# A change to a kernel

A Trainium2 kernel in raw Bass. Each change is traced through the code before it is run; then its result is given, and at the end why.

## The inputs

From the reference program:

~~~python
D_MODEL = 1024
BATCH = 1
SEQ = 512
DEPTH = 2
CHUNK = 64
N_MIXERS = 2
N_A_LAYERS = (DEPTH + 1) // 2
N_B_LAYERS = DEPTH // 2
SGU_CHUNK = 2 * CHUNK
SGU_HALF = D_MODEL
SGU_GROUPS = 16
SGU_GROUP_DIM = SGU_HALF // SGU_GROUPS
RWKV_HEAD_DIM = 64
RWKV_HEADS = D_MODEL // RWKV_HEAD_DIM
DECAY_LORA = 64
AAA_LORA = 64
GATE_LORA = 160
GN_EPS = 64e-5
N_SHIFT_MIX = 6
FFN_DIM = 2816
CONV_WIDTH = 3
RMS_EPS = 1e-6
GRID_W = 64
NORM_EPS = 1e-6
NA_HEADS = 8
NA_HEAD_DIM = 64
NA_WIDTH = NA_HEADS * NA_HEAD_DIM
NA_KH_MAX = 8
NA_KW = 16
SSD_D_INNER = D_MODEL
SSD_HEAD_DIM = 64
SSD_HEADS = SSD_D_INNER // SSD_HEAD_DIM
SSD_GROUPS = 4
SSD_STATE = 128
SSD_CONV = 4
SSD_CHUNK = 128
SSD_CONV_DIM = SSD_D_INNER + 2 * SSD_GROUPS * SSD_STATE
DT_MIN = 0.001
DT_MAX = 0.1
EVEN_SPLITS = [NA_WIDTH, 2 * NA_WIDTH, 3 * NA_WIDTH,
               3 * NA_WIDTH + SSD_D_INNER,
               3 * NA_WIDTH + SSD_D_INNER + SSD_CONV_DIM]
EVEN_MIX_WIDTH = NA_WIDTH + SSD_D_INNER
def setup_inputs(seed=0):
    out = dict(first_inputs(seed))
    for name, value in second_inputs(seed + 1).items():
        if name != "x":
            out[name + "_2"] = value
    return out
def setup_inputs(seed=0):
    import zlib
    import numpy as np
    out = dict(_drawn_inputs(seed))
    spreads = {}
    factors = {'sgu_g_v': 3.076,
     'rwkv_w1': 8.0,
     'rwkv_w2': 8.0,
     'rwkv_a1': 8.0,
     'rwkv_a2': 8.0,
     'rwkv_ln_b': 4.823,
     'na_q_norm_2': 8.0,
     'na_k_norm_2': 8.0,
     'na_rel_bias_2': 8.0,
     'ssd_conv_b_2': 5.096,
     'ssd_D_2': 7.26,
     'ssd_out_norm_2': 3.558,
     'odd_mix_norm_2': 8.0,
     'gqa_q_norm_2': 8.0,
     'gqa_k_norm_2': 8.0,
     'ffn_norm_2': 3.324}
    for name, (base, spread) in spreads.items():
        noise = np.random.default_rng([zlib.crc32(name.encode()), seed]).standard_normal(out[name].shape)
        drawn = base * np.exp(spread * noise) if base else spread * noise
        out[name] = __import__('jax').numpy.asarray(drawn.astype(out[name].dtype))
    for name, factor in factors.items():
        out[name] = (out[name] * factor).astype(out[name].dtype)
    return out
~~~

## The kernel

This version passes the check below. Parts that the changes do not touch are left out, as marked.

~~~python
from contextlib import ExitStack, contextmanager
import numpy as np
import concourse.bass as bass
from concourse import mybir
F32 = mybir.dt.float32
F32R = mybir.dt.float32r
ACT = mybir.ActivationFunctionType
ALU = mybir.AluOpType
AX = mybir.AxisListType.X
P = 128
T = 512
D = 1024
KD = D // P
CH = 128
NCH = T // CH
FFN = 2816
KF = FFN // P
HD = 64
BLOCK = 32
NH = 16
# ... lines 21 to 32 left out
def places(parts):
    at, out = 0, {}
    for name, n in parts:
        out[name] = at
        at += n
    return out, at
CONST_AT, CONST_COLS = places(CONST_PARTS)
VECTOR_AT, VECTOR_COLS = places(VECTOR_PARTS)
def build(nc, dram, out):
    with ExitStack() as whole:
        def sbuf(name, shape):
            return whole.enter_context(nc.sbuf_tensor(name, shape, F32))
        def alias(name, at, shape):
            return nc.alloc_sbuf_tensor_at(name, shape, F32R, offset=at)
# ... lines 47 to 66 left out
        psum = whole.enter_context(nc.psum_tensor("psum", [P, 8, T], F32))
# ... lines 68 to 111 left out
        def col(name, i=0, n=1, rows_=slice(0, P)):
# ... lines 113 to 124 left out
        ORDER = ["sgu_in", "sgu_out", "up0", "down0", "rwkv_k", "rwkv_r", "rwkv_v", "rwkv_o", "up1", "down1",
# ... lines 126 to 132 left out
        class Stream:
            def __init__(self, name):
# ... lines 135 to 137 left out
                self.first = first_unit[name]
# ... lines 139 to 167 left out
        def load_stream(sp, name):
            st = Stream(name)
            def body(g):
                for r in range(st.body):
                    if isinstance(g, int) and g == 0 and r < R:
                        continue
                    sp.wait_ge(unit_done, g * st.body + (st.first - R + r + 1))
                    load_unit(sp, st, g, r)
            loop(sp, st.groups, body)
            at = ORDER.index(name) + 1
            if at < len(ORDER):
                for r in range(R):
                    sp.wait_ge(unit_done, st.first + st.units - R + r + 1)
                    load_unit(sp, Stream(ORDER[at]), 0, r)
# ... lines 182 to 214 left out
        def products(pe, name, rhs, taken, ready=None, bank_free=None, after_first=None, after_unit=None, bank_of=None):
            st = Stream(name)
            def body(g):
                for r in range(st.body):
                    m, k0, nk, last = st.place(r)
                    tile = m
                    wait(pe, unit_low, g * st.body + (st.first + r + 1))
                    first = isinstance(g, int) and g == 0
                    if bank_of:
                        m = bank_of(g * st.tiles + m)
                    elif k0 == 0:
                        if first and bank_free:
                            bank_free(m)
                        wait(pe, taken, g * st.tiles + (m + 1 - st.tiles))
                    for k in range(nk):
                        if ready and first and tile == 0:
                            ready(k0 + k)
                        x_high, x_low = rhs(k0 + k)
                        blk = slice(k * P, (k + 1) * P)
# ... lines 234 to 241 left out
                    if first and r == 0 and after_first:
# ... lines 243 to 246 left out
        def split_high(act, st, g, r):
            nk = st.place(r % st.body)[2]
            n = g * st.body + (st.first + r)
            turn = g * (16 * st.body // R) + 16 * ((st.first + r) // R + 1)
# ... lines 251 to 253 left out
        def split_low(dve, st, g, r, ops=nc.vector):
            nk = st.place(r % st.body)[2]
            dve.wait_ge(unit_high, g * st.body + (st.first + r + 1))
            ops.tensor_tensor(ring_low[:, r % R, 0:nk * P], ring[:, r % R, 0:nk * P],
                                    high_r[:, r % HIGHS, 0:nk * P].bitcast(F32), ALU.subtract).then_inc(unit_low, 1)
        def split_and_read(eng, name, split, read=None, inputs=None, early=None, after_first=None, side=None):
            st = Stream(name)
            following = (ORDER + [None])[ORDER.index(name) + 1]
            def body(g):
                for r in range(st.body):
                    m, _, _, last = st.place(r)
                    done = lambda: eng.wait_ge(unit_done, g * st.body + (st.first + r + 1))
# ... lines 266 to 345 left out
        def norm(src, dst, n, sums_of, gain, scale, guard, guard_op, parts=None, squares_ready=False):
            with phase("squared", "summed", "guarded", "rooted", "inverted", "spread_done", "scaled", "high_done",
# ... lines 348 to 365 left out
                def _(pe):
                    for i in range(sums):
# ... lines 368 to 372 left out
                        else:
                            t = order[i]
                            nc.tensor.matmul(psum[strip(sums_of.strip_of(t)), 4, :], sums_of.gather(t), work[:, i % 4, :],
                                             start=sums_of.first(t), stop=sums_of.last(t, n)).then_inc(summed, 1)
# ... lines 377 to 411 left out
        def strip(q):
            return slice(q * 32, (q + 1) * 32)
        class Heads:
# ... lines 415 to 420 left out
            def first(i):
# ... lines 422 to 424 left out
            def spread(i):
                at = CONST_AT["head_strips"] + i // 4 * P
                return const[strip(i % 4), at:at + P]
        class Groups:
# ... lines 429 to 434 left out
            def first(i):
# ... lines 436 to 438 left out
            def spread(i):
                at = CONST_AT["ident"] + i // 2 * 32
                return const[strip(i // 2), at:at + 1].to_broadcast([32, P])
# ... lines 442 to 485 left out
        class ToEven(Handed):
            def __init__(self):
                super().__init__(XH, XL, lambda i: col("even_in_g", i))
            def squares(self, act, i, m, totalled, gain_squared, gain_used):
                first = isinstance(i, int) and i == 0
                if first:
                    act.wait_ge(totalled, 1)
                wait(act, gain_used, i - 2)
                nc.scalar.activation(square_sum[:, :] if first else arena[:, ZS + m % 2, :], tile_of(resid, i), ACT.Square,
# ... lines 495 to 629 left out
        def sgu():
# ... lines 631 to 645 left out
            with phase(*(f"x_loaded{i}" for i in range(KD)), "vec_loaded", "const_loaded", "ws_loaded", "squared", "added", "totalled",
                       "rooted", "inverted", "scaled", "taken", "v_squared", "v_summed", "gained", "v_turned", "v_kept",
                       "v_totalled", "v_guarded", "v_rooted", "v_inverted", "v_scaled", "v_scaled_pool", "masked", "mixed", "kept_act",
                       "kept_dve", "y_turned", "y_made", "y_high", "y_low", "y_low_pool") as \
                    (block, *x_loaded, vec_loaded, const_loaded, ws_loaded, squared, added, totalled,
                     rooted, inverted, scaled, taken, v_squared, v_summed, gained, v_turned, v_kept,
                     v_totalled, v_guarded, v_rooted, v_inverted, v_scaled, v_scaled_pool, masked, mixed, kept_act,
# ... lines 653 to 675 left out
                def _(pe):
# ... lines 677 to 683 left out
                    def mix(pair):
                        if pair == 0:
                            pe.wait_ge(masked, 1)
# ... lines 687 to 725 left out
                def _(pool):
                    pool.wait_ge(ws_loaded, 16)
                    pool.wait_ge(const_loaded, 16)
                    nc.gpsimd.tensor_tensor(wcv, wcv, con("le").unsqueeze(1).to_broadcast([P, NH, P]), ALU.mult).then_inc(masked, 1)
# ... lines 730 to 812 left out
                def _(dve):
                    def scale(n):
                        dve.wait_ge(unit_done, st.first + n + 1)
# ... lines 816 to 875 left out
            def ready(pe):
                def of(k):
# ... lines 878 to 881 left out
                return of
            feed_forward(0, after, two_parts(YH, U), None, ready, lambda pe: lambda m: pe.wait_ge(scaled, TILES - 3 + m))
        def rwkv():
            XN, XX, MX, RR, KK, VV, WW, AA = (8 * i for i in range(8))
            UNITS, BLOCKS = 4 * NCH, P // BLOCK
# ... lines 887 to 898 left out
            w2, a2 = flat(work[:, 0:2, :]), flat(work[:, 2:4, :])
            hidden_w, hidden_a, hidden_g, hidden_g_rest = rows[0:HD + 1, 0, :], rows[HD:P, 1, :], rows[:, 2, :], rows[0:32, 3, :]
            rates = whole_of(XX).rearrange("p (c f) -> p c f", c=NCH)
            chunk_in = small[:, 96:128].rearrange("p (i c) -> p i c", c=NCH)
            scl = small[:, 64:96].rearrange("p (i c) -> p i c", c=NCH)
            vt = whole_of(MX).rearrange("p (c f) -> p c f", c=NCH)
            yt = whole_of(VV).rearrange("p (c f) -> p c f", c=NCH)
            def heads(slot):
                return tile(slot).rearrange("p (h t) -> p h t", h=4)
            def kept(u, kind):
                return heads(XX + 3 if kind == N else (XX, XN)[u % 2] + kind - 1)
            carried = [heads(XN + 3 + b) for b in range(2)]
            solved = [shrink[:, :].rearrange("p (h t) -> p h t", h=4), heads(XN + 5)]
            def squares_of_blocks(x):
                return x.rearrange("p (a b) -> p a b", b=BLOCK)
            diagonal = [squares_of_blocks(flat(rows[:, 0:2, :])), squares_of_blocks(span(XX + 4, 2))]
            lower = [squares_of_blocks(span(WW, 2)), squares_of_blocks(span(XX + 6, 2))]
# ... lines 916 to 922 stand in the diff
                return (rows[:, 0, :], rows[:, 1, :]) if i < 4 else (tile(MX + 1), tile(MX + 3))
            def whole_w(i):
                return work[:, i, :] if i < 4 else tile(WW + i)
            def place(u):
                c, i0 = u % 8 // 2, 4 * (u // 8) + 2 * (u % 2)
                return c, slice(c * CH, (c + 1) * CH), i0
            def changes(u):
                return u % 8 < 6
            def changes_before(u):
                return 6 * (u // 8) + min(u % 8, 6)
            def additions_before(u):
                return 4 * (u // 8) + max(u % 8 - 2, 0)
            def quarter(b):
                return slice(b * BLOCK, (b + 1) * BLOCK)
            def score_operands(u, j, kind):
                c, cs, i0 = place(u)
                i, e = divmod(j, 2)
                ps = slice(e * HD, (e + 1) * HD)
                mine = arena[ps, (KK if kind in (AK, RK) else AA) + i0 + i, cs]
                other = arena[ps, RR + i0 + i, cs] if kind in (RB, RK) else whole_w(i0 + i)[ps, cs]
# ... lines 943 to 945 left out
            def by_heads(x, n):
                c = slice(0, NCH) if n == 0 else slice(n - 1, n)
                x = x.rearrange("p (c h) -> p c h", c=NCH)[:, c, 0:8] if n == 0 else x.rearrange("p (c h) -> p c h", c=NCH)[:, c, 8:16]
                return x
            def pieces(x, n):
                c, f = (slice(0, NCH), slice(0, T)) if n == 0 else (slice(n - 1, n), slice(T, 2 * T))
# ... lines 952 to 985 left out
            def mix(which, i, to):
                return nc.vector.scalar_tensor_tensor(out=to, in0=tile(XX + i), scalar=col("mu", i + which * KD), in1=tile(XN + i),
                                                      op0=ALU.mult, op1=ALU.add)
            with phase("lw1_loaded", "w2_loaded", "a2_loaded", "ones_row",
# ... lines 990 to 995 left out
                       "cleared", "scored", "masked", "spread_out", "carried_done", "carried_kept", "bk_turned", "bk_kept",
                       "z_done", "z_kept", "first_done", "first_kept", "round_done", "round_kept", "y_done", "y_kept",
# ... lines 998 to 1000 left out
                    (block, lw1_loaded, w2_loaded, a2_loaded, ones_row,
# ... lines 1002 to 1007 left out
                     cleared, scored, masked, spread_out, carried_done, carried_kept, bk_turned, bk_kept,
                     z_done, z_kept, first_done, first_kept, round_done, round_kept, y_done, y_kept,
# ... lines 1010 to 1013 left out
                def _(sp):
# ... lines 1015 to 1019 left out
                    sp.wait_ge(y_done, 8)
                    sp.wait_ge(spread_out, 8 * BLOCKS)
# ... lines 1022 to 1024 left out
                def _(pe):
# ... lines 1026 to 1028 left out
                    def gather(i):
                        pe.wait_ge(squared, i + 1)
                        nc.tensor.matmul(psum[strip(i % 4), 7, :], Heads.gather(i), inverse[:, i % 2, :], start=Heads.first(i),
                                         stop=Heads.last(i, KD)).then_inc(gathered, 1)
                    def low_rank(n):
# ... lines 1034 to 1037 left out
                        for at, m, to, x in ((0, 64, psum[0:HD, 4, :], 0), (64, 64, psum[HD:P, 4, :], 1),
                                             (128, 128, psum[:, 5, :], 2), (256, 32, psum[0:32, 6, :], 2)):
                            mm = nc.tensor.matmul(to, lw1[:, n, at:at + m], low_rank_in[x], start=(n == 0), stop=(n == KD - 1))
# ... lines 1041 to 1067 left out
                    def spread_and_sum(i):
# ... lines 1069 to 1072 left out
                        if i == 4:
                            pe.wait_ge(diagonal_kept, 4 * BLOCKS)
# ... lines 1075 to 1084 left out
                    def pair_of_units(n):
                        if n % 4 == 0:
                            pe.wait_ge(hats_done, n + 4)
                        if n % 4 >= 2:
                            pe.wait_ge(diagonal_kept, BLOCKS * (n - 1))
# ... lines 1090 to 1096 left out
                    def score(u, step):
                        if u == 0:
                            pe.wait_ge(diagonal_kept, 8 * BLOCKS)
                        elif u == 1:
                            pe.wait_ge(v_taken, 8)
                        else:
                            pe.wait_ge(masked, 4 * (u - 1) + 2 * step + 2)
                        for w, kind in enumerate(((N, RB), (AK, RK))[step]):
                            for j in range(4):
                                i, e = divmod(j, 2)
                                lhs, rhs = score_operands(u, j, kind)
                                at = (2 * w + i) * P
                                mm = nc.tensor.matmul(psum[:, score_bank(u, step) + e, at:at + P], lhs, rhs, start=True, stop=True)
# ... lines 1110 to 1131 left out
                    def token_products(name, x):
                        st = Stream(name)
                        for n in range(st.units):
                            half, kp = divmod(n, 4)
                            pe.wait_ge(unit_low, st.first + n + 1)
                            order = [(k, c) for c in range(NCH) for k in range(2)] if kp in (0, 3) else [(k, c) for k in range(2) for c in range(NCH)]
                            for k, c in order:
# ... lines 1139 to 1143 left out
                                    pe.wait_ge(v_taken, c + 1)
                                cs, ms = slice(c * CH, (c + 1) * CH), slice(k * T, (k + 1) * T)
                                x_high, x_low = x(2 * kp + k)
                                nc.tensor.matmul(psum[:, c, :], x_high[:, cs], high_r[:, n % HIGHS, ms], start=(kp == 0 and k == 0), stop=False)
                                nc.tensor.matmul(psum[:, c, :], x_low[:, cs], high_r[:, n % HIGHS, ms], start=False, stop=False)
                                mm = nc.tensor.matmul(psum[:, c, :], x_high[:, cs], ring_low[:, n % R, ms], start=False,
                                                      stop=(kp == 3 and k == 1))
                                if kp == 3 and k == 1 and c < NCH - 1:
                                    mm.then_inc(v_done, 1)
                            mm.then_inc(unit_done, 1)
                            with_v(n)
                    products(pe, "rwkv_k", two_parts(RR, VV), k_taken,
                             lambda k: pe.wait_ge(k_low_pool, k + 1) if k < ON_POOL else pe.wait_ge(k_low, k + 1 - ON_POOL), after_unit=with_k)
                    products(pe, "rwkv_r", two_parts(MX, WW), r_taken, lambda k: pe.wait_ge(r_low, k + 1),
                             lambda m: pe.wait_ge(k_taken, 5 + m), after_unit=with_r)
                    token_products("rwkv_v", two_parts(VV, XN))
                    def values(u, j, n=1):
# ... lines 1161 to 1175 stand in the diff
                        if u:
                            pe.wait_ge(round_kept, 3 * u)
                        else:
                            pe.wait_ge(v_taken, 8)
                        if c:
                            pe.wait_ge(s_kept, 2 * changes_before(u - 1))
                        for j in range(4):
                            if c and j % 2 == 0:
                                nc.tensor.matmul(psum[:, 5, j * HD:(j + 2) * HD], whole_w(i0 + j // 2)[:, cs],
                                                 state[:, i0 + j // 2, :], start=True, stop=False)
                            mm = nc.tensor.matmul(psum[:, 5, j * HD:(j + 1) * HD], kept(u, AK)[:, j, :],
                                                  values(u, j), start=(c == 0), stop=(c == 0 or j % 2 == 1))
                        mm.then_inc(z_done, 1)
# ... lines 1189 to 1196 stand in the diff
                            pe.wait_ge(round_kept, 3 * u + n)
# ... lines 1198 to 1207 stand in the diff
                        if not changes(u):
                            return
                        if u:
                            pe.wait_ge(s_kept, 2 * changes_before(u))
                        else:
                            pe.wait_ge(masked, 4)
                        for w, slot in enumerate((AA, KK)):
                            for i in range(2):
                                tr = nc.tensor.transpose(psum[:, 6, (2 * w + i) * P:(2 * w + i + 1) * P],
                                                         arena[:, slot + i0 + i, cs], con("ident"))
                        tr.then_inc(bk_turned, 1)
                    def bonus_sums(h):
                        pe.wait_ge(paired, KD)
                        pe.wait_ge(post_loaded, 16)
                        for i in range(KD):
                            q = i % 4
                            nc.tensor.matmul(psum[q * 32:(q + 1) * 32, 7, HALF:2 * HALF], r_k_heads[:, i * 32:(i + 1) * 32],
# ... lines 1225 to 1229 left out
                    def gate(n):
                        if n == 0:
                            pe.wait_ge(g2_loaded, 16)
                            pe.wait_ge(masked, 4 * UNITS)
# ... lines 1234 to 1236 left out
                    def gate_rest(m):
                        pe.wait_ge(rest_spread, 3)
                        for n in range(m, m + 4):
                            q = slice(n % 4 * 32, n % 4 * 32 + 32)
# ... lines 1241 to 1255 left out
                    def output(u):
                        c, cs, i0 = place(u)
                        pe.wait_ge(round_kept, 3 * u + 3)
                        pe.wait_ge(masked, 4 * u + 4)
# ... lines 1260 to 1265 left out
                        for j in range(4):
# ... lines 1267 to 1270 left out
                            nc.tensor.matmul(o, kept(u, RB)[:, j, :], corrected[u % 2][:, j * HD:(j + 1) * HD],
# ... lines 1272 to 1274 left out
                        mm.then_inc(y_done, 1)
                    def change(u):
                        if not changes(u):
                            return
                        pe.wait_ge(bk_kept, changes_before(u) + 1)
                        pe.wait_ge(round_kept, 3 * u + 3)
                        for i in range(2):
                            o = psum[:, 6, i * P:(i + 1) * P]
                            nc.tensor.matmul(o, bk[:, i * P:(i + 1) * P], corrected[u % 2][:, i * P:(i + 1) * P], start=True, stop=False)
                            mm = nc.tensor.matmul(o, bk[:, (2 + i) * P:(3 + i) * P], values(u, 2 * i, 2), start=False, stop=True)
                        mm.then_inc(s_done, 1)
                    carry(0)
                    for u in range(UNITS):
                        more = u + 1 < UNITS
                        corrections_in(u)
                        if u:
                            output(u - 1)
                        solve_blocks(u)
                        if u:
                            change(u - 1)
                        if more:
                            score(u + 1, 0)
                        else:
                            gate(0)
                            gate(1)
                        round_of(u, 0)
                        if more:
                            score(u + 1, 1)
                        else:
                            gate(2)
                        round_of(u, 1)
                        if not more:
# ... lines 1307 to 1316 stand in the diff
                        turn_output(i)
                    for n in range(4, KD):
                        gate(n)
                    gate_rest(4)
                    for i in range(4, KD):
                        turn_output(i)
                @block.scalar
                def _(act):
                    nc.scalar.activation(inverse[:, 1, :], resid[:, KD - 1, :], ACT.Square).then_inc(last_squared, 1)
                    act.wait_ge(totalled, 1)
                    nc.scalar.activation(inverse[:, 0, :], psum[:, 4, :], ACT.Ln, bias=con("eps", 1), scale=1.0 / D).then_inc(rooted, 1)
                    act.wait_ge(rooted, 1)
                    nc.scalar.activation(inverse[:, 0, :], inverse[:, 0, :], ACT.Exp, scale=-0.5).then_inc(inverted, 1)
                    def k_part_high(i):
                        act.wait_ge(k_mixed, i + 1)
                        nc.scalar.activation(rounded(RR)[:, i, :], tile(VV + i), ACT.Copy).then_inc(k_high, 1)
                    act.wait_ge(share_ready, 1)
# ... lines 1334 to 1385 left out
                    def keep_diagonal(n):
                        act.wait_ge(pair_scored, n + 1)
                        for b in range(BLOCKS):
                            to = diagonal[n // 4][quarter(b), 8 * (n % 4):8 * (n % 4) + 8, :]
                            src = psum[quarter(b), 4 + 2 * (n % 2):6 + 2 * (n % 2), :].rearrange("p e (k t) -> p e k t", k=4)
                            nc.scalar.activation(to.rearrange("p (k e) t -> p e k t", e=2), src[:, :, :, quarter(b)],
# ... lines 1392 to 1403 left out
                    def spread(u):
# ... lines 1405 to 1410 left out
                        for b in range(BLOCKS):
                            nc.scalar.activation(solved[u % 2][quarter(b), :, quarter(b)],
                                                 diagonal[u // 8][quarter(b), 4 * (u % 8):4 * (u % 8) + 4, :],
                                                 ACT.Copy).then_inc(spread_out, 1)
# ... lines 1415 to 1426 left out
                    def keep_carried(u):
                        act.wait_ge(carried_done, u + 1)
                        if u >= 2:
                            act.wait_ge(round_done, 3 * (u - 1))
                        nc.scalar.activation(carried[u % 2], psum[:, 4, :].rearrange("p (h t) -> p h t", h=4), ACT.Copy).then_inc(carried_kept, 1)
                    def keep_keys(u):
                        if not changes(u):
# ... lines 1434 to 1438 left out
                        nc.scalar.activation(bk, psum[:, 6, :], ACT.Copy).then_inc(bk_kept, 1)
                    def keep_y(u):
                        c, _, i0 = place(u)
                        act.wait_ge(y_done, u + 1)
                        at = c * NH + 2 * i0
                        for j in range(4):
                            nc.scalar.activation(yt[:, c, (2 * i0 + j) * HD:(2 * i0 + j + 1) * HD], psum[:, 7, j * HD:(j + 1) * HD],
                                                 ACT.Copy, accum_out=mean[:, at + j:at + j + 1]).then_inc(y_summed, 1)
                        if u in (8, 9):
                            nc.scalar.activation(bonus_rows[:, (u - 8) * HALF:(u - 7) * HALF], psum[:, 7, HALF:2 * HALF], ACT.Copy)
                        if u in (10, 11):
                            for b in range(2):
                                to = bonus[:, (2 * (u - 10) + b) * NH:(2 * (u - 10) + b + 1) * NH]
                                src = psum[:, 7, HALF + b * P:HALF + (b + 1) * P].rearrange("p (q n) -> p q n", q=4)[:, :, 0:4]
                                nc.scalar.activation(to.rearrange("p (a q e) -> p q a e", a=2, q=4),
                                                     src.rearrange("p q (a e) -> p q a e", a=2), ACT.Copy)
                        act.wait_ge(y_summed, 4 * u + 4)
                        nc.scalar.activation(mean[:, at:at + 4], mean[:, at:at + 4], ACT.Copy, scale=-1.0 / HD).then_inc(y_mean, 1)
                        act.wait_ge(y_mean, u + 1)
                        for j in range(4):
                            x = psum[:, 7, j * HD:(j + 1) * HD]
                            sq = nc.scalar.activation(x, x, ACT.Square, bias=mean[:, at + j:at + j + 1],
                                                      accum_out=var[:, at + j:at + j + 1])
# ... lines 1462 to 1500 left out
                def _(dve):
# ... lines 1502 to 1520 left out
                    def low_rank_mix(n):
# ... lines 1522 to 1524 left out
                        for which, to in zip((1, 4, 5), low_rank_in):
                            mix(which, n, to).then_inc(low_rank_mixed, 1)
# ... lines 1527 to 1566 left out
                    def mask(u, n):
                        kind = (N, RB, AK, RK)[n]
                        if u >= 2 and kind in (RB, AK):
                            dve.wait_ge(y_done, u - 1)
                        if u and kind == N:
                            dve.wait_ge(carried_done, u)
                        dve.wait_ge(scored, 2 * u + n // 2 + 1)
                        bank = score_bank(u, n // 2)
                        by = con("block_low") if kind == N else con("lt") if kind == AK else con("le")
                        at = n % 2 * 2 * P
                        nc.vector.tensor_tensor(kept(u, kind).rearrange("p (i e) t -> p e i t", e=2),
                                                psum[:, bank:bank + 2, at:at + 2 * P].rearrange("p e (i t) -> p e i t", t=P),
                                                by.unsqueeze(1).unsqueeze(1).to_broadcast([P, 2, 2, P]),
                                                ALU.mult).then_inc(masked, 1)
                    def during_v(g, m, done):
                        n = 4 * g + m
                        if n == 0:
                            dve.wait_ge(r_taken, KD)
                            dve.wait_ge(diagonal_kept, 4 * BLOCKS)
                            turn_in(0).then_inc(turned_in, 1)
                        if n < 4:
                            hats(n + 4)
                        if n == 6:
                            dve.wait_ge(diagonal_kept, 8 * BLOCKS)
                            turn_in(1).then_inc(turned_in, 1)
                            for k in range(4):
                                mask(0, k)
                            dve.wait_ge(steps0, SUBSTITUTED)
                            turn_back(0).then_inc(turned_back, 1)
                    split_and_read(dve, "rwkv_k", split_low, during_k)
                    split_and_read(dve, "rwkv_r", split_low, during_r)
                    split_and_read(dve, "rwkv_v", split_low, during_v)
                    def keep_z(u):
                        dve.wait_ge(z_done, u + 1)
# ... lines 1601 to 1616 stand in the diff
                        c, cs, i0 = place(u)
                        dve.wait_ge(s_done, changes_before(u) + 1)
                        for e in range(2):
                            ps, f = slice(e * HD, (e + 1) * HD), slice(e * HD, (e + 1) * HD)
                            s0 = state[ps, i0:i0 + 2, f]
                            new = psum[ps, 6, 0:2 * P].rearrange("p (i f) -> p i f", i=2)[:, :, f]
                            sc = scl[ps, i0:i0 + 2, c:c + 1].to_broadcast([HD, 2, HD])
                            if c:
                                nc.vector.tensor_tensor(s0, new, s0, ALU.add).then_inc(s_added, 1)
                                dve.wait_ge(s_added, 2 * additions_before(u) + e + 1)
                                nc.vector.tensor_tensor(s0, s0, sc, ALU.mult).then_inc(s_kept, 1)
                            else:
                                nc.vector.tensor_tensor(s0, new, sc, ALU.mult).then_inc(s_kept, 1)
                    def variance(n, kept_units):
                        dve.wait_ge(y_kept, kept_units)
                        x = by_heads(var, n)
                        nc.vector.tensor_scalar(x, x, 1.0 / HD, 64e-5, ALU.mult, ALU.add).then_inc(var_ready, 1)
                    def invert(n):
                        dve.wait_ge(y_rooted, n + 1)
                        x = by_heads(var, n)
                        nc.vector.reciprocal(x, x).then_inc(y_inverted, 1)
                        if n == 4:
                            dve.wait_ge(y_inverted, 5)
                    def output_low(i):
                        dve.wait_ge(o_high, i + 1)
                        nc.vector.tensor_tensor(rounded(RR)[:, i, :], tile(RR + i), rounded(XN)[:, i, :].bitcast(F32),
                                                ALU.subtract).then_inc(o_low_last, 1)
                    dve.wait_ge(unit_done, v_end)
                    dve.wait_ge(cleared, 1)
                    nc.vector.memset(state, 0.0).then_inc(cleared, 1)
                    nc.vector.memset(solved[1], 0.0).then_inc(cleared, 1)
                    for u in range(UNITS):
                        more = u + 1 < UNITS
                        keep_z(u)
# ... lines 1651 to 1670 stand in the diff
                            invert((u - 9) // 2)
                    variance(4, UNITS)
                    invert(4)
                    for n, (with_, op) in enumerate(((spread_over(mean, 4), ALU.add), (spread_over(var, 4), ALU.mult),
                                                     (ln_w_of(4), ALU.mult), (v_of(4), ALU.add))):
                        if n:
                            dve.wait_ge(normed_dve, n)
                        if n == 2:
                            dve.wait_ge(post_loaded, 16)
                        if n == 3:
                            dve.wait_ge(last_bonus, 1)
                        nc.vector.tensor_tensor(y_of(4), y_of(4), with_, op).then_inc(last_applied if n == 3 else normed_dve, 1)
                    for i in range(KD):
                        dve.wait_ge(y_turned, i + 1)
                        dve.wait_ge(g2_kept, i + 1)
                        nc.vector.scalar_tensor_tensor(out=tile(RR + i), in0=psum[:, 4 + i % 4, :], scalar=col("ln_b", i), in1=tile(KK + i),
                                                       op0=ALU.add, op1=ALU.mult).then_inc(gated, 1)
# ... lines 1688 to 1691 left out
                def _(pool):
# ... lines 1693 to 1719 left out
                    nc.gpsimd.memset(solved[0], 0.0).then_inc(cleared, 1)
# ... lines 1721 to 1723 left out
                    pool.wait_ge(y_done, 8)
# ... lines 1725 to 1727 left out
                    def whiten(n):
# ... lines 1729 to 1732 left out
                        for to, with_, op in ((y, spread_over(mean, n), ALU.add), (y, spread_over(var, n), ALU.mult),
                                              (y, ln_w_of(n), ALU.mult), (v, spread_over(bonus, n), ALU.mult)):
                            if n == 0 and to is v:
                                pool.wait_ge(y_kept, 12)
                            wait(pool, normed_pool, done[0])
                            nc.gpsimd.tensor_tensor(to, to, with_, op).then_inc(normed_pool, 1)
# ... lines 1739 to 1748 left out
                    pool.wait_ge(y_done, UNITS)
# ... lines 1750 to 1765 left out
        def even():
# ... lines 1767 to 1788 left out
            HEADS, UNITS, GW = NH, 2 * NH, 4 * HD
            def dtx(u):
                return span(20, 4)[:, (u % 8) * 256:(u % 8 + 1) * 256].rearrange("p (c f) -> p c f", c=NCH)
            def masked(grp, back):
# ... lines 1793 to 1815 left out
            def half(e):
                return slice(e * HD, (e + 1) * HD)
# ... lines 1818 to 1830 left out
            GROUPS_FIRST, GROUP_LAST = slice(0, 96), slice(96, P)
            (cleared_before, dt_loaded, dt_high_done, dt_low_done, totalled, guarded, rooted, inverted, first_inverted,
             scaled, biased, tap0, tap1, tap3, dt_done, dt_scaled) = even_early
            with phase("silu_done", "normed", "dt_turned", "dt_kept", "abs_done", "exp_done", "ln_done", "gains_done", "dt_ready",
# ... lines 1835 to 1837 left out
                       "bc_done", "bc_kept", "b_turned", "b_kept", "state_done", "first_kept", "decayed", "state_kept",
# ... lines 1839 to 1843 left out
                    (block, silu_done, normed, dt_turned, dt_kept, abs_done, exp_done, ln_done, gains_done, dt_ready,
# ... lines 1845 to 1847 left out
                     bc_done, bc_kept, b_turned, b_kept, state_done, first_kept, decayed, state_kept,
# ... lines 1849 to 1854 left out
                def _(sp):
# ... lines 1856 to 1859 left out
                    for n in range(R, TILES):
                        sp.wait_ge(unit_done, st.first + n - R + 1)
# ... lines 1862 to 1879 left out
                    for r in range(R):
                        sp.wait_ge(unit_done, following.first - R + r + 1)
# ... lines 1882 to 1884 left out
                def _(pe):
# ... lines 1886 to 1896 left out
                    def rates():
                        pe.wait_ge(dt_low_done, 1)
                        for k in range(KD):
                            x_high, x_low = x_parts(k)
                            w = slice(k * 32, (k + 1) * 32)
# ... lines 1902 to 1909 left out
                    def sums():
                        pe.wait_ge(rate_ready, 1)
                        for c in range(NCH):
                            for back in range(2):
                                d = slice(c * 32 + back * 16, c * 32 + back * 16 + 16)
# ... lines 1915 to 1931 left out
                    def gather(i):
# ... lines 1933 to 1935 left out
                        nc.tensor.matmul(psum[strip(i % 4), 7, :], Heads.gather(i), work[:, i % 4, :], start=Heads.first(i),
# ... lines 1937 to 1952 left out
                    def products_bc(grp):
# ... lines 1954 to 1958 left out
                        for i in range(NCH):
                            s = slice(i * P, (i + 1) * P)
                            mm = nc.tensor.matmul(psum[:, 4, s], arena[:, BT + grp, s], arena[:, CT + grp, s], start=True, stop=True)
                        mm.then_inc(bc_done, 1)
                        for i in range(NCH):
                            s = slice(i * P, (i + 1) * P)
# ... lines 1965 to 1978 left out
                    def states(grp, which):
# ... lines 1980 to 1983 left out
                        for k in which:
                            if k == 2:
                                pe.wait_ge(first_kept, grp + 1)
# ... lines 1987 to 2067 left out
                    def gather_gated(j):
                        pe.wait_ge(gate_squared, j + 1)
                        nc.tensor.matmul(psum[strip(Groups.strip_of(j)), 6, :], Groups.gather(j), square[j % 2], start=Groups.first(j),
# ... lines 2071 to 2140 left out
                def _(act):
# ... lines 2142 to 2176 left out
                    def argue(u):
# ... lines 2178 to 2180 left out
                        for i in range(NCH):
                            s = slice(i * P, (i + 1) * P)
# ... lines 2183 to 2185 left out
                    def scan_unit(u):
                        act.wait_ge(argued, 4 * (u + 1))
                        nc.scalar.activation(work[:, u % 4, :], work[:, u % 4, :], ACT.Exp, scale=-1.0).then_inc(expd, 1)
                        if u % 8 == 4:
# ... lines 2190 to 2192 left out
                            nc.scalar.activation(state_after[0], psum[:, 4, :], ACT.Copy).then_inc(first_kept, 1)
# ... lines 2194 to 2225 left out
                    def root(ps):
                        act.wait_ge(gate_guarded, 1 if ps is GROUPS_FIRST else 2)
                        nc.scalar.activation(gate_roots[ps], rows[ps, 0, :], ACT.Sqrt).then_inc(gate_rooted, 1)
# ... lines 2229 to 2306 left out
                def _(dve):
# ... lines 2308 to 2327 left out
                    def read(g, m, done):
# ... lines 2329 to 2336 left out
                        tap(0, slice(2, T), slice(0, T - 2), tap0)
                        dve.wait_ge(tap0, i + 1)
                        tap(1, slice(1, T), slice(0, T - 1), tap1)
                        dve.wait_ge(tap1, i + 1)
                        tap(3, slice(0, T - 1), slice(1, T), tap3)
                    def mask(grp):
                        dve.wait_ge(bc_done, grp + 1)
                        for back in range(2):
                            nc.vector.tensor_tensor(by_chunk(masked(grp, back)), by_chunk(psum[:, 4, :]),
                                                    con("ge" if back else "le").unsqueeze(1).to_broadcast([P, NCH, P]),
                                                    ALU.mult).then_inc(bc_kept, 1)
                    def carry(grp, which):
                        for k in which:
                            new, old = state_after[k], state_after[k - 1]
                            if k == 1:
                                dve.wait_ge(first_kept, grp + 1)
                                if grp:
                                    dve.wait_ge(brought, 4 * grp)
                            else:
                                dve.wait_ge(state_kept, 2 * grp + 1)
                            for back in range(2):
                                nc.vector.tensor_tensor(by_head(new, back, back + 1), by_head(old, back, back + 1),
                                                        heads_of(OVER, 3 - k if back else k, grp, back, back + 1),
                                                        ALU.mult).then_inc(decayed, 1)
                            dve.wait_ge(decayed, 4 * grp + 2 * k)
                            dve.wait_ge(state_done, 3 * grp + k + 1)
                            nc.vector.tensor_tensor(new, psum[:, 4 + k % 2, :], new, ALU.add).then_inc(state_kept, 1)
# ... lines 2364 to 2379 left out
                    def scan_unit(u):
# ... lines 2381 to 2383 left out
                        nc.vector.tensor_tensor(work[:, u % 4, :], work[:, u % 4, :], masked(u // 8, u % 2), ALU.mult).then_inc(weighted, 1)
                        first = 4 * (u // 8 - 1)
                        if u >= 8 and u % 8 in (2, 3):
                            bring(first + u % 8 - 2)
                        if u % 8 == 4:
                            if u > 8:
                                bring(first + 2)
                                bring(first + 3)
                        if u % 8 == 5:
                            carry(u // 8, (1,))
                        if u % 8 == 6:
                            carry(u // 8, (2,))
                        if u % 8 == 7 and u + 8 < UNITS:
                            mask(u // 8 + 1)
# ... lines 2398 to 2427 left out
                    def guard(ps):
                        dve.wait_ge(gate_gathered, 6 if ps is GROUPS_FIRST else KD)
                        nc.vector.tensor_scalar(rows[ps, 0, :], psum[ps, 6, :], 1.0 / 256, 1e-6, ALU.mult, ALU.add).then_inc(gate_guarded, 1)
                    def invert(ps):
                        dve.wait_ge(gate_rooted, 1 if ps is GROUPS_FIRST else 2)
                        nc.vector.reciprocal(rows[ps, 0, :], gate_roots[ps]).then_inc(gate_inverted, 1)
# ... lines 2434 to 2447 left out
                    def beside(n):
# ... lines 2449 to 2497 left out
                        if n == VALUES - 1:
                            mask(0)
# ... lines 2500 to 2598 left out
        def gqa():
# ... lines 2600 to 2614 left out
            def half(e):
                return slice(e * HD, (e + 1) * HD)
# ... lines 2617 to 2620 left out
            def value_cols(j, e):
                kv = j // 4 * 2 + e
                return slice(kv * HD, (kv + 1) * HD)
# ... lines 2624 to 2628 left out
            with phase("rope_loaded", "squared", "gathered", "head_rooted", "head_inverted", "head_spread", "head_scaled", "rotated",
# ... lines 2630 to 2647 left out
                def _(pe):
# ... lines 2649 to 2652 left out
                    def gather(s):
# ... lines 2654 to 2659 left out
                        nc.tensor.matmul(psum[strip(i % 4), 4, :], Heads.gather(i), work[:, s % 4, :], start=Heads.first(i),
# ... lines 2661 to 2807 left out
                def _(dve):
                    def scale(n):
                        dve.wait_ge(unit_done, st.first + n + 1)
# ... lines 2811 to 2938 left out
def layouts(a):
# ... lines 2940 to 2972 left out
    for m in range(KD):
        q, at = m % 4, D + m // 4 * P
        post[q * 32:(q + 1) * 32, at:at + P] = a["rwkv_g2"][0][P:, m * P:(m + 1) * P]
# ... lines 2976 to 3018 left out
~~~

## The check

Each version is built for the chip and then run in the instruction-level simulator with its race detector on. The run must end, and the outputs must be finite and agree with the reference within bounds. A version can fail by a data race, a semaphore race, a deadlock, NaN or inf, wrong values, a read of memory that it has not written, or a refusal by the build. The simulator fills memory that was never written with NaN and refuses most reads of bytes that still belong to an earlier tile. The race detector takes semaphore waits and drains, with what follows from them, as order. Queue order serves between TensorE's matmuls and transposes, except in the row-tile case below; on another engine it does not order a compute instruction's write after an earlier compute instruction's read, whatever the distance. It also counts as data races, when nothing orders them, two engines on one PSUM bank and 32-partition quadrant, reads included; two matmuls from different row tiles of one tiling mode into one bank and quadrant; and two Pool instructions in which different Q7 cores both read or both write the same 16 partitions, the cores being counted from each operand's start partition. A wait on an engine's compute instruction covers its earlier compute instructions. Most reads of SBUF or PSUM bytes last written under another tensor's name are refused, padding included.

## Change 1, to the kernel above

~~~diff
--- before.py
+++ after.py
@@ -916,7 +916,8 @@
             inv_flat = [span(WW + 2, 2), flat(inverse[:, :, :])]
             inv = [squares_of_blocks(x) for x in inv_flat]
             wf = span(WW, 4)
-            bk, z, first, second, third = wf[:, 0:512], wf[:, 512:768], wf[:, 768:1024], wf[:, 1024:1280], wf[:, 1280:1536]
+            bk, z = wf[:, 0:512], wf[:, 512:768]
+            ROUNDS = ((slice(0, 32), slice(32, 64)), (slice(0, 64), slice(64, 128)), (slice(64, 96), slice(96, 128)))
             corrected = [wf[:, 1536:1792], wf[:, 1792:2048]]
             state = flat(spare[:, 2:4, :]).rearrange("p (i f) -> p i f", i=KD)
             def powers(i):
@@ -1161,15 +1162,17 @@
                         c, _, i0 = place(u)
                         f = (2 * i0 + j) * HD
                         return vt[:, c, f:f + n * HD]
-                    def carry(u):
-                        pe.wait_ge(masked, 4 * u + 1 if u else 2)
-                        pe.wait_ge(spread_out, BLOCKS * (u + 1))
-                        if u:
-                            pe.wait_ge(carried_kept, u)
-                        for j in range(4):
+                    def carry(u, heads_of_four=range(4)):
+                        if heads_of_four[0] == 0:
+                            pe.wait_ge(masked, 4 * u + 1 if u else 2)
+                            pe.wait_ge(spread_out, BLOCKS * (u + 1))
+                            if u:
+                                pe.wait_ge(carried_kept, u)
+                        for j in heads_of_four:
                             mm = nc.tensor.matmul(psum[:, 4, j * P:(j + 1) * P], kept(u, N)[:, j, :], solved[u % 2][:, j, :],
                                                   start=True, stop=True)
-                        mm.then_inc(carried_done, 1)
+                        if heads_of_four[-1] == 3:
+                            mm.then_inc(carried_done, 1)
                     def corrections_in(u):
                         c, cs, i0 = place(u)
                         pe.wait_ge(masked, 4 * u + 3)
@@ -1189,8 +1192,10 @@
                     def solve_blocks(u):
                         pe.wait_ge(z_kept, u + 1)
                         for j in range(4):
-                            mm = nc.tensor.matmul(psum[:, 5, (4 + j) * HD:(5 + j) * HD], solved[u % 2][:, j, :],
-                                                  z[:, j * HD:(j + 1) * HD], start=True, stop=True)
+                            for g in range(2):
+                                ps = slice(g * HD, (g + 1) * HD)
+                                mm = nc.tensor.matmul(psum[ps, 5, (4 + j) * HD:(5 + j) * HD], solved[u % 2][ps, j, ps],
+                                                      z[ps, j * HD:(j + 1) * HD], start=True, stop=True)
                         mm.then_inc(first_done, 1)
                     def round_of(u, n):
                         if n:
@@ -1198,10 +1203,10 @@
                         else:
                             pe.wait_ge(first_kept, u + 1)
                             pe.wait_ge(carried_kept, u + 1)
-                        x = (first, second, third)[n]
+                        of, to = ROUNDS[n]
                         for j in range(4):
-                            mm = nc.tensor.matmul(psum[:, 5, (4 * (n % 2) + j) * HD:(4 * (n % 2) + j + 1) * HD], carried[u % 2][:, j, :],
-                                                  x[:, j * HD:(j + 1) * HD], start=True, stop=True)
+                            mm = nc.tensor.matmul(psum[to, 5, (4 + j) * HD:(5 + j) * HD], carried[u % 2][of, j, to],
+                                                  corrected[u % 2][of, j * HD:(j + 1) * HD], start=True, stop=True)
                         mm.then_inc(round_done, 1)
                     def turn_keys(u):
                         c, cs, i0 = place(u)
@@ -1307,10 +1312,10 @@
                             gate(3)
                         turn_keys(u)
                         if more and not changes(u):
-                            carry(u + 1)
+                            carry(u + 1, range(2))
                         round_of(u, 2)
-                        if more and changes(u):
-                            carry(u + 1)
+                        if more:
+                            carry(u + 1, range(4) if changes(u) else range(2, 4))
                     output(UNITS - 1)
                     gate_rest(0)
                     for i in range(4):
@@ -1601,16 +1606,16 @@
                         nc.vector.tensor_copy(z, psum[:, 5, 0:4 * HD]).then_inc(z_kept, 1)
                     def keep_first(u):
                         dve.wait_ge(first_done, u + 1)
-                        nc.vector.tensor_copy(first, psum[:, 5, 4 * HD:8 * HD]).then_inc(first_kept, 1)
+                        nc.vector.tensor_copy(corrected[u % 2], psum[:, 5, 4 * HD:8 * HD]).then_inc(first_kept, 1)
                     def keep_round(u, n):
                         dve.wait_ge(round_done, 3 * u + n + 1)
-                        if n == 0:
+                        if n:
+                            dve.wait_ge(round_kept, 3 * u + n)
+                        else:
                             dve.wait_ge(first_kept, u + 1)
-                        if n == 2 and u >= 2:
-                            dve.wait_ge(y_done, u - 1)
-                        to = (second, third, corrected[u % 2])[n]
-                        at = 4 * HD * (n % 2)
-                        nc.vector.tensor_tensor(to, psum[:, 5, at:at + 4 * HD], first, ALU.add).then_inc(round_kept, 1)
+                        _, to = ROUNDS[n]
+                        x = corrected[u % 2][to, :]
+                        nc.vector.tensor_tensor(x, psum[to, 5, 4 * HD:8 * HD], x, ALU.add).then_inc(round_kept, 1)
                     def keep_state(u):
                         if not changes(u):
                             return
@@ -1651,20 +1656,22 @@
                         keep_first(u)
                         if u:
                             keep_state(u - 1)
+                        if more:
+                            mask(u + 1, 0)
                         keep_round(u, 0)
                         if u == UNITS - 1:
                             invert(3)
                         if more:
-                            mask(u + 1, 0)
                             mask(u + 1, 1)
                         keep_round(u, 1)
                         if more:
                             mask(u + 1, 2)
-                            mask(u + 1, 3)
                         if u == 5:
                             dve.wait_ge(steps1, SUBSTITUTED)
                             turn_back(1).then_inc(turned_back, 1)
                         keep_round(u, 2)
+                        if more:
+                            mask(u + 1, 3)
                         if u in (8, 10, 12, 14):
                             variance((u - 8) // 2, u)
                         if u in (9, 11, 13):
~~~

### Trace

1. Hunks, in order.
 - Names: `first, second, third` go. `ROUNDS` gives (of, to) pairs: 0:32→32:64, 0:64→64:128, 64:96→96:128.
 - `carry`: takes a range of heads. Waits come only with head 0, the `carried_done` increment only with head 3; bank 4.
 - `solve_blocks`: eight 64×64 matmuls into bank 5, columns 256:512.
 - `round_of`: small matmuls reading `carried[of, to]` and `corrected[of]`, all into bank 5 columns 256:512.
 - Unit loop on PE: carry is split around round 2 where `changes(u)` is false.
 - `keep_first` writes `corrected[u % 2]`; `keep_round` updates it in place; the `y_done` wait is removed.
 - DVE loop: `mask(u+1,0)` moves before `keep_round(u,0)`, and `mask(u+1,3)` after `keep_round(u,2)`.

2. Arithmetic. The old code formed f + C(f + C(f + Cf)), where C is the transpose of `carried`, strictly lower over four 32-blocks. The new one sets x1 = f1 + C10·x0, then x2 and x3 receive C·(x0,x1), then x3 receives C32·x2. Those are all six block products, each once. `spread` writes only `solved[u % 2][quarter(b), :, quarter(b)]`, over buffers cleared by `memset(solved[0], 0.0)` and `memset(solved[1], 0.0)`. The 64-wide diagonal squares therefore hold everything nonzero, and the dropped products were zeros. The result agrees up to rounding.

3. Operand legality. Round 0 has K=32 from partition 0 and output at 32; round 1 has K=64 from 0 and output 64:128; round 2 has K=32 from 64 and output 96:128. `lhsT` and `rhs` start on the same partition each time. The tensor-engine page of the Trainium skill asks that row position follow the operands' start and column position the output's start, at 0/32/64/96; all do. On DVE, `psum[to, 5, 256:512]` and `x` share a start quadrant, and only one input is PSUM and one SBUF. The output is fp32 in SBUF.

4. Do the two row tiles in `solve_blocks` collide? g=0 uses rows 0:64 and writes quadrants 0 and 1; g=1 uses rows 64:128 and writes quadrants 2 and 3. The PSUM page of the Trainium skill reports the measured error for different row tiles in one bank × quadrant. These share a bank but never a quadrant, so the check's rule is not met.

5. Between different row tiles of one tiling mode in one bank and quadrant queue order does not serve, so bank 5 needs semaphores. Following u=0:
 - z matmuls, then DVE copies, then `pe.wait_ge(z_kept, u + 1)` = 1 before solving.
 - Solve, `first_done`=1, DVE copies all of 256:512, `first_kept`=1, then round 0 waits for 1.
 - Round 0 gives `round_done`=1, DVE adds, `round_kept`=1; round 1 waits 3·0+1=1.
 - `round_kept`=2 releases round 2; `round_kept`=3 releases `corrections_in(1)` through `round_wait` 3u=3.
 PE and DVE thus never share bank 5. The reuse of columns 256:512 is safe, because `first` has been copied whole before any round overwrites a quadrant. Every small group has start=True, and the z group is finished before them, so cleared written-bits harm no open group.

6. Correction to step 5: the wait in `corrections_in` is `pe.wait_ge(round_kept, 3 * u)`; the value 3 for u=1 stands.

7. Removed `y_done` wait. Does `keep_first(u)` overwrite `corrected[u % 2]` while unit u-2 still reads it? Its readers are `output(u-2)` and `change(u-2)`, both issued in PE iteration u-1. `solve_blocks(u)` comes in iteration u. `dve.wait_ge(first_done, u + 1)` therefore covers them: a wait on an engine's compute instruction covers its earlier compute instructions, and matmuls complete in program order. For u=2: output(0) and change(0) are in iteration 1, the awaited solve in iteration 2. In iteration u itself, `output(u-1)` and `change(u-1)` read the other buffer. For u=15, unit 13's readers ran in iteration 14.

8. DVE on itself. `keep_round(u,0)` reads what `keep_first` wrote, after `first_kept` ≥ u+1. For n=1 and 2 the waits are `round_kept` ≥ 3u+1 and 3u+2, covering the earlier writes too. The write over unit u-2's last result is ordered through PE's `round_kept` wait, then `first_done`.

9. PE reads against DVE writes in `corrected`. Round 0 reads 0:32 and DVE then writes 32:64 after `round_done`. Round 1 reads 0:64, already updated by `round_kept` 3u+1. Round 2 reads 64:96 after 3u+2. `output(u)` and `change(u)` wait for 3u+3.

10. Earlier owner of the bytes. `corrected[0]` and `corrected[1]` are tile WW+3, which is also part of `inv[0]` = `span(WW + 2, 2)`. Now the first write is `keep_first(0)`. The substitution is awaited by `dve.wait_ge(steps0, SUBSTITUTED)` before `turn_back(0)`. A DVE read of those bytes in `turn_back(0)` would be ordered before the write by `turned_back`, then spread, then `pe.wait_ge(spread_out, BLOCKS)` in `carry(0)`, then `first_done`. The waits inside `spread` are left out. The old `second` also lay in `inv[0]` (WW+2) and used that same chain, so the dependence itself is not new. All 128 partitions are written, as arena, before round 0 reads them.

11. `mask(u+1,0)` moved earlier. It waits `carried_done` ≥ u+1, given by `carry(u)` at the end of iteration u-1 (or `carry(0)` up front), and `scored` ≥ 2u+3, given by `score(u+1,0)`. On PE that score comes before `round_of(u,0)` and waits only for `masked` ≥ 4u+2, met in the previous DVE iteration. No cycle arises. The single N buffer's reader `carry(u)` has finished by that wait.

12. `mask(u+1,3)` moved later; the order 0,1,2,3 is kept, so `masked` counts keep their meaning.
 - `corrections_in(u+1)` needs 4u+7, which is mask 2.
 - `score(u+2,1)` and `output(u+1)` need 4u+8, both asked in iteration u+1 or later.
 - `gate(0)` needs 64 at u=15; mask(15,3) follows `keep_round(14,2)`, whose round 2 is already issued.
 - RK's old readers are covered by the `y_done` wait in mask 1 and 2.
 At u=5, `turn_back(1)` now precedes mask(6,3). Pool's lines for `steps1` are left out, but nothing printed ties them to mask(6,3).

13. Split carry. At u=6 heads 0 and 1 wait `masked` ≥ 29, which is mask(7,0), done before `keep_round(6,0)`. They also wait for `spread_out` and `carried_kept` ≥ 7. Heads 2 and 3 follow round 2 with no further waits needed, and increment `carried_done` once. At u=0 the full range waits and increments once; at u=15 there is none. `keep_carried` writes `carried[u % 2]` after `round_done` ≥ 3(u-1), still exactly the last reader of unit u-2.

14. Weighing. No printed line leaves an access unordered, a count unmet or an operand illegal. The riskiest new access is `keep_first` writing straight into `corrected[u % 2]` without `y_done`; `dve.wait_ge(first_done, u + 1)` closes it. Left-out waits in `spread` and left-out lines of `score_bank` are a small remaining doubt. The forecast is a pass.

Verdict before the run: it passes the check (chance of passing: 88 in 100).

### Result

The version passed the check. It also gave the right result on a Trainium2 chip.

## Why change 1 passed

A near version failed with a data race:

~~~text
PsumBankConflict: PSUM bank conflict (core 0): DVE READ(psum) and the earlier PE WRITE(psum) both use PSUM bank 5, partitions 96-127, and nothing orders them: the earlier instruction is PE instruction #3088 and engine DVE is only synchronized with PE instructions through #3084.
Prior Instruction I-4286 :  PE Matmult out=[dt.float32@psum_set+2752:[[4096, 128], [1, 64]]] in=[dt.float32@arena_set+8640:[[32768, 128], [1, 64]], dt.float32@arena_set+896:[[32768, 128], [1, 128]]] start_tensor_calc=True stop_tensor_calc=True tile_size=(128, 128) tile_position=(0, 0)  update:S[z_done_2]++1
[cut]
~~~

From that version to this one (the hunks that bear on the fault; 2 others are left out):

~~~diff
--- before.py
+++ after.py
@@ -1163,17 +1163,21 @@
                         f = (2 * i0 + j) * HD
                         return vt[:, c, f:f + n * HD]
-                    def carry(u):
-                        pe.wait_ge(masked, 4 * u + 1 if u else 2)
-                        pe.wait_ge(spread_out, BLOCKS * (u + 1))
-                        if u:
-                            pe.wait_ge(carried_kept, u)
-                        for j in range(4):
+                    def carry(u, heads_of_four=range(4)):
+                        if heads_of_four[0] == 0:
+                            pe.wait_ge(masked, 4 * u + 1 if u else 2)
+                            pe.wait_ge(spread_out, BLOCKS * (u + 1))
+                            if u:
+                                pe.wait_ge(carried_kept, u)
+                        for j in heads_of_four:
                             mm = nc.tensor.matmul(psum[:, 4, j * P:(j + 1) * P], kept(u, N)[:, j, :], solved[u % 2][:, j, :],
                                                   start=True, stop=True)
-                        mm.then_inc(carried_done, 1)
+                        if heads_of_four[-1] == 3:
+                            mm.then_inc(carried_done, 1)
                     def corrections_in(u):
                         c, cs, i0 = place(u)
                         pe.wait_ge(masked, 4 * u + 3)
-                        if u == 0:
+                        if u:
+                            pe.wait_ge(round_kept, 3 * u)
+                        else:
                             pe.wait_ge(v_taken, 8)
                         if c:
~~~

The easiest break is PSUM bank 5. `corrections_in(u)` writes z into columns 0:256 of all 128 partitions, while the preceding `keep_round(u - 1, 2)` has DVE read `psum[to, 5, 4 * HD:8 * HD]` with `to` = 96:128. The columns are disjoint, but bank and quadrant are shared. The check counts that as a conflict, and the Trainium skill's PSUM page says such a collision raises an error even at disjoint columns.

The line that holds is `pe.wait_ge(round_kept, 3 * u)`. It makes PE wait until all three additions of unit u-1 are done.

The near version lacks it: its test is `if u == 0:` only. The remaining `pe.wait_ge(masked, 4 * u + 3)` is met by `mask(u, 2)`, which DVE runs before `keep_round(u - 1, 2)`. The message fits: the PE write updates `z_done_2`, and offset 2752 is 5·512 + 192, so it is the j = 3 z matmul. The DVE read is on partitions 96-127, likely `keep_round(u - 1, 2)`. Both start and stop are True, so c is 0 and the `s_kept` wait is skipped. For other c that wait reaches only `keep_state(u - 2)`, which is also before that read.

The trace in hindsight. The forecast was right. Step 5 decided it: `round_kept` 3 releases `corrections_in(1)`, after the three additions of unit 0. Two details are false. Step 5 says "through `round_wait` 3u=3"; no such name is printed, the code waits on `round_kept`, and step 6 restores the line without naming the slip. Step 11 says `score(u+1,0)` "waits only for `masked` ≥ 4u+2"; at u=0 the printed branch is `pe.wait_ge(v_taken, 8)`. Step 7's list of readers leaves out `round_of(u - 2, n)`, which now also reads `corrected[u % 2]`; it is issued earlier, so the same `first_done` wait covers it. Step 14 put the riskiest place at `keep_first` rather than at z against the last addition. Steps 2, 10 and 11 leaned partly on left-out lines of `spread` and `score`; the pass settles for the simulator that they leave no detected race or deadlock.

To carry over. When work on a PSUM bank is cut into partition slices and a wait is dropped or replaced, check that the next writer of that bank waits for the last reader in every quadrant it touches, even at other columns, and that the semaphore value left comes after that read on the reader's engine.
